# A change to a kernel

A Trainium2 kernel in raw Bass. Each change is traced through the code before it is run; then its result is given, and at the end why.

## The inputs

From the reference program:

~~~python
D_MODEL = 1024
BATCH = 1
SEQ = 256
DEPTH = 2
GRID_W = 64
CTX_LEN = 256
N_MIXERS = 3
N_MOD = 9
D_FF = 2816
MACARON_W = 0.5
NORM_EPS = 1e-6
NEG_INF = -1e9
DA_HEADS = 8
DA_HEAD_DIM = 64
DA_Q_BLOCK = 128
ROPE_BASE = 10000.0
ROPE_PAIRS = DA_HEAD_DIM // 4
NA_HEADS = 16
NA_HEAD_DIM = D_MODEL // NA_HEADS
NA_ROWS = 8
NA_COLS = 16
RW_HEAD = 64
RW_HEADS = D_MODEL // RW_HEAD
RW_DECAY_LORA = 64
RW_AAA_LORA = 64
RW_GATE_LORA = 160
RW_LN_EPS = 64e-5
RMS_EPS = 1e-6
Q_BLOCK = 128
MLA_HEADS = 4
MLA_NOPE = 64
MLA_ROPE = 32
MLA_V = 64
MLA_Q_LORA = 256
MLA_KV_LORA = 128
MLA_WIDTH = MLA_HEADS * MLA_V
ROPE_THETA = 10000.0
GDN_HEADS = 4
GDN_DK = 128
GDN_DV = 128
GDN_CONV = 4
GDN_CHUNK = 64
GDN_WIDTH = GDN_HEADS * GDN_DV
MOBA_HEADS = 4
MOBA_DH = 64
MOBA_BLOCK = 256
MOBA_TOPK = 3
MOBA_WIDTH = MOBA_HEADS * MOBA_DH
T5_BUCKETS = 32
T5_MAX_DIST = 2048
MIX_WIDTH = MLA_WIDTH + GDN_WIDTH + MOBA_WIDTH
IN_COLS = sum(IN_SIZES)
_drawn_inputs = setup_inputs
def setup_inputs(seed=0):
    out = dict(first_inputs(seed))
    for name, value in second_inputs(seed + 1).items():
        if name != "x":
            out[name + "_2"] = value
    return out
def setup_inputs(seed=0):
    import zlib
    import numpy as np
    out = dict(_drawn_inputs(seed))
    spreads = {}
    factors = {'da_subln_g': 3.15,
     'na_rpb': 5.884,
     'norm_w_2': 6.126,
     'mla_q_norm_2': 8.0,
     'mla_kv_norm_2': 8.0,
     'gdn_norm_w_2': 8.0,
     't5_table_2': 3.663,
     'final_norm_w_2': 2.808}
    for name, (base, spread) in spreads.items():
        noise = np.random.default_rng([zlib.crc32(name.encode()), seed]).standard_normal(out[name].shape)
        drawn = base * np.exp(spread * noise) if base else spread * noise
        out[name] = __import__('jax').numpy.asarray(drawn.astype(out[name].dtype))
    for name, factor in factors.items():
        out[name] = (out[name] * factor).astype(out[name].dtype)
    return out
~~~

## The kernel

This version passes the check below. Parts that the changes do not touch are left out, as marked.

~~~python
from contextlib import ExitStack, contextmanager
import numpy as np
import concourse.bass as bass
from concourse import mybir
F32 = mybir.dt.float32
F32R = mybir.dt.float32r
ALU = mybir.AluOpType
ACT = mybir.ActivationFunctionType
AX = mybir.AxisListType
P = 128
D = 1024
DC = D // P
CTX, SEQ = 256, 256
T = CTX + SEQ
TT = T // P
# ... lines 16 to 40 left out
CONST_COLS = {}
def _constants():
# ... lines 43 to 45 left out
    parts["ident"] = np.eye(P, dtype=f)
    parts["flip"] = np.eye(P, dtype=f)[::-1]
    parts["ones"] = np.ones((P, P), f)
# ... lines 49 to 71 left out
    parts["cos"], parts["sin"] = np.cos(a).astype(f), np.sin(a).astype(f)
# ... lines 73 to 81 left out
    c96, s96 = np.ones((P, SEQ), f), np.zeros((P, SEQ), f)
    for m in range(NOPE, MLA_QK):
        c96[m], s96[m] = np.cos(a2[(m - NOPE) % 16]), np.sin(a2[(m - NOPE) % 16])
# ... lines 85 to 100 left out
    for k, v in parts.items():
        CONST_COLS[k] = (at, at + v.shape[1])
        at += v.shape[1]
    return np.ascontiguousarray(np.concatenate(list(parts.values()), axis=1))
CONSTS = _constants()
class Tally:
    def __init__(self):
        self.n, self.term = 0, None
    def up(self, k=1):
        self.n += k
        return self.now()
    def now(self):
        return self.n if self.term is None else self.term + self.n
class Banks(Tally):
# ... lines 115 to 117 left out
    def take(self):
        bank = self.first + self.n % self.count
        free = self.n // self.count
        if self.turn is not None:
# ... lines 122 to 126 left out
        before = [t.n for t, _ in tallies]
# ... lines 128 to 139 left out
def build(nc, A, out, const, tab_dram, rows_dram):
    with ExitStack() as ctx:
        def sb(name, shape):
            return ctx.enter_context(nc.sbuf_tensor(name, shape, F32))
        def sem(name):
            return ctx.enter_context(nc.semaphore(name))
        banks = ctx.enter_context(nc.psum_tensor("banks", [P, 8, 512], F32))
        psum = [banks[:, b, :] for b in range(8)]
        hT = sb("hT", [P, DC, T])
        with nc.sbuf_tensor("scratch", [P, 2 * DC * T], F32) as scratch:
            pass
        uR = ctx.enter_context(nc.sbuf_tensor("uR", [P, 2, DC, T], F32R))
        with nc.sbuf_tensor("gR", [P, 2, F0, T], F32R) as gR:
            pass
        big = sb("big", [P, 24 * T])
        yT = sb("yT", [P, DC, T])
        wraw = sb("wraw", [P, 2, SLOT])
        wh = ctx.enter_context(nc.sbuf_tensor("wh", [P, 2, SLOT], F32R))
        wl = ctx.enter_context(nc.sbuf_tensor("wl", [P, 2, SLOT], F32R))
        cst = sb("cst", [P, CONSTS.shape[1]])
        vec = sb("vec", [P, 4, P])
        mod = sb("mod", [P, LAYERS, N_MOD * DC, 2])
        coefA = sb("coefA", [P, 6, DC, 2])
        coefG = sb("coefG", [P, 6, DC, 2])
# ... lines 164 to 171 stand in the diff
        prob = sb("prob", [P, 2, 2, T])
        probT = sb("probT", [P, 2, TT, P])
        maskb = sb("maskb", [P, 2, SEQ])
        probn = sb("probn", [P, 2, T])
        negm = sb("negm", [P, 2, 2, 2])
        rsum = sb("rsum", [P, 2, 2, 2])
        t5w = sb("t5w", [33, 5])
        galog = sb("galog", [P, LAYERS, 2, GH])
        gs = sb("gs", [P, 16, GN])
# ... lines 181 to 188 left out
        sqh = ada_buf[:, 256:256 + T]
        sums1 = maskb[:, 0, 0:8 * TT]
# ... lines 191 to 197 left out
        def c(name):
            a, b = CONST_COLS[name]
            return cst[:, a:b]
# ... lines 201 to 244 left out
        yflat = yT[:, :, :].rearrange("p a b -> p (a b)")
        cvo = three(piece(yflat, 12 * SEQ), 12)
        EG = three(piece(yflat, GH * P), GH)
        qg = EG
# ... lines 249 to 255 stand in the diff
            return vec[:, 0, (l * 6 + g) * DC:(l * 6 + g + 1) * DC]
        V_C, V_CC, V_NW = 96, 104, 112
        V_FIN, V_SUB, V_Q, V_KV, V_GN = 72, 80, 81, 85, 87
        x_in = sem("x_in")
# ... lines 260 to 283 left out
        small_full = sem("small_full")
# ... lines 285 to 297 left out
        diag_ready = sem("diag_ready")
        n_ready = sem("n_ready")
        ga_full = sem("ga_full")
# ... lines 301 to 367 left out
        block = ctx.enter_context(nc.Block())
        def da_items():
            for h in range(8):
                for t in range(TT):
# ... lines 372 to 376 left out
        def na_items():
            for p in range(NA_H // 2):
                for t in range(SEQ // P):
                    yield dict(
                        q=[bigc[64 * j:64 * j + 64, p, CTX + t * P:CTX + t * P + P] for j in range(2)],
                        k=[bigc[64 * j:64 * j + 64, 8 + p, :] for j in range(2)], pair=p, tile=t,
                        v=[[vtok[:, kt, (2 * p + j) * 64:(2 * p + j) * 64 + 64] for kt in range(TT)] for j in range(2)])
# ... lines 384 to 435 left out
        def hy_products():
            plan, uses, full = {}, [0] * 8, dict.fromkeys("wg", 0)
# ... lines 438 to 458 left out
        HP = hy_products()
# ... lines 460 to 481 left out
        def da_products():
            plan, uses, full, turn = {}, [0] * 8, 0, 0
# ... lines 484 to 493 left out
            for n in DA_STEPS:
                g, i = da_unit(n)
                if i is not None and n >= -5:
                    take(("unit", n), n + 10 if n < -4 else None)
                if da_rot(n) is not None:
                    take(("rot", n), 6 + n % 2 if n < 0 else None)
                for what, after in (("stats", 3), ("spread", 4)):
                    h = da_head(n, after)
                    if h is not None:
# ... lines 503 to 507 left out
        GA, GA_USES = da_products()
# ... lines 509 to 511 left out
        def na_products():
            plan, uses, full, turn = {}, list(GA_USES), GA["spread", 7][2], 0
            for m in range(-8, 24):
                bank = 6 if m == -6 else m + 10 if m < -4 else turn % 2
                turn += m >= -4
                full += 1
                plan["unit", m] = (bank, uses[bank], full)
                uses[bank] += 1
            return plan, uses
        NG, NG_USES = na_products()
# ... lines 522 to 536 left out
        def _(sp):
            sp.dma_start(cst[:, :], const).then_inc(const_in, 16)
# ... lines 539 to 553 left out
            sp.dma_start(stage[:, 0:2, :], A["ctx"][0].rearrange("(m p) n -> p m n", p=P)).then_inc(x_in, 16)
# ... lines 555 to 596 left out
            def cut(view, b, width, c0=0):
                if isinstance(b, int):
                    return view[:, :, c0 + b * width:c0 + (b + 1) * width]
                return view[:, :, bass.ds(b * width + c0, width)]
# ... lines 601 to 606 left out
            for st in run:
# ... lines 608 to 622 left out
                elif st == "na":
                    w = A["na_w_in"][0].rearrange("(k p) n -> p k n", p=P)
                    base = A["na_rpb"][0, 0, 0, 0:1]
                    def tables(hh):
                        for t in range(2):
                            for rr in range(2):
                                r = 2 * t + 1 - rr
                                at_ = base.offset + (hh * HH * RPB_R + NA_ROWS - 1 - r) * RPB_C + NA_COLS - GRID_W
                                src = bass.AP(tensor=base.tensor, offset=at_, ap=[[1, GRID_W], [RPB_R * RPB_C, HH], [1, SPAN]])
                                sp.dma_start(rawb[t][hh][64 * rr:64 * rr + 64], src).then_inc(rawb_in[hh], 16)
                    for b in range(12):
# ... lines 634 to 639 left out
                        elif b == 7:
                            src = bass.AP(tensor=tab_dram.tensor, offset=tab_dram.offset, ap=[[1, P], [TAB, 5], [1, SEQ]])
# ... lines 642 to 657 left out
                    for b in range(4):
                        block_in(b % 2, columns(w, DC, 256)(b % 2, b))
            sp.wait_ge(out_ready, 1)
            sp.dma_start(out[0].rearrange("(m p) n -> p m n", p=P), stage[:, 0:2, :]).then_inc(out_done, 16)
# ... lines 662 to 667 stand in the diff
            return (CTX, [1]) if st in ("ffn11", "na") else (0, [0, 1])
        def triple(st, k):
            return ring3[:, 0 if k == 0 else 1 + k % 2] if st.startswith("ffn") else bigc[:, 3 * k:3 * k + 3, :]
        SUB = {"ffn00": (0, 0), "da": (0, 1), "ffn01": (0, 2), "ffn10": (1, 0), "na": (1, 1), "ffn11": (1, 2)}
        ident, flip, ones, upto = c("ident"), c("flip"), c("ones"), c("upto")
        STEPS = MLA_QK ** -0.5
        @block.tensor
        def _(pe):
            gemm, small, opsum = Banks(0, 4), Banks(4, 2), Banks(6, 2)
            tl = {k: Tally() for k in ("u", "g", "w", "sq", "sum", "diag", "qkv", "v", "probn", "probT", "bias", "on",
                                       "vh", "aa", "ada", "adat", "p", "sq2")}
            mm = nc.tensor.matmul
            def ada_mul(w, landed, value, o=psum[6]):
# ... lines 681 to 685 left out
                for k in range(DC):
                    for j in range(4):
                        ins = mm(o[32 * j:32 * j + 32, 0:P], sc[:, k, :], w[:, k, j * P:j * P + P],
                                 start=(k == 0), stop=(k == DC - 1))
                ins.then_inc(ada_full, 1)
            def ada_turn(o=psum[7]):
# ... lines 692 to 696 left out
                nc.tensor.transpose(o[:, 0:P], adarow, ident).then_inc(ada_turned, 1)
# ... lines 698 to 702 left out
            def bank(pool, frees):
                b, full, free = pool.take()
# ... lines 705 to 709 left out
            def sbank():
                return bank(small, small_free)
            def stats(groups, nt):
                o = sbank()
                for g, parts in enumerate(groups):
                    for t in range(nt):
                        for k, a in enumerate(parts):
# ... lines 717 to 726 stand in the diff
                stats([[normsum[:, c0:T], yT[:, DC - 1, c0:T]]], (T - c0) // P)
                spread(T - c0)
            def postnorm(st, c0):
                total, last8 = triple(st, 0), triple(st, DC - 1)
                nt = (T - c0) // P
                pe.wait_ge(sum_ready, tl["sum"].up())
                stats([[total[:, a, c0:T]] for a in (0, 2, 1)], nt)
                pe.wait_ge(sq_ready, tl["sq"].up(DC))
                stats([[last8[:, 0, c0:T]]], nt)
                pe.wait_ge(p_ready, tl["p"].up())
                pe.wait_ge(sq2_ready, tl["sq2"].up(DC))
                stats([[last8[:, a, c0:T]] for a in (2, 1)], nt)
                spread(T - c0)
                spread(T - c0)
            def product3(o, parts):
                for n, (a, b, wait) in enumerate(parts):
                    if wait is not None:
# ... lines 744 to 746 left out
            def product_step(o, a, b, first, last):
                mm(o, a[0], b[0], start=first, stop=False)
                mm(o, a[0], b[1], start=False, stop=False)
                return mm(o, a[1], b[0], start=False, stop=last)
# ... lines 751 to 780 left out
            def da_heads():
# ... lines 782 to 785 left out
                def ga(*key):
                    slot, before, _ = GA[key]
                    if before:
                        pe.wait_ge(ga_free[slot], before)
                    return psum[slot]
                ws = [weights(b, DC, 256) for b in range(2)]
                w = ws[1]
                os = [ga("unit", n) for n in range(-8, -5)]
                for ins in together(os, ws, lambda k: both(u2, k), [u0 + 2 * (k + 1) for k in range(DC)]):
                    ins.then_inc(ga_full, 1)
                for n in DA_STEPS:
                    g, i = da_unit(n)
                    if i is not None:
                        if n >= -5 and i in (0, 2, 4):
                            w = weights((3 * g + i // 2) % 2, DC, 256)
                        if n >= -5:
                            o = ga("unit", n)
                        if i < 4:
                            j = i % 2
                            if n >= -5:
                                product3(o, [(both(w, k, slice(j * P, j * P + P)), both(u2, k), None)
                                             for k in range(DC)]).then_inc(ga_full, 1)
                        else:
                            t = i - 4
                            product3(o[:, 0:256], [(both(u2, k, slice(t * P, t * P + P)), both(w, k), None)
                                                   for k in range(DC)]).then_inc(ga_full, 1)
                        j = da_rot(n)
                        if j is not None:
                            pe.wait_ge(qkv_ready, qkv0 + 4 * g + j + 1)
                            o = ga("rot", n)
                            mm(o[:, 0:SEQ], c("rot"), bigc[:, 8 * (j // 2) + 2 * g + j % 2, CTX:T],
                               start=True, stop=True).then_inc(ga_full, 1)
                    h = da_head(n, 3)
                    if h is not None:
                        pe.wait_ge(sq_ready, tl["sq"].up())
                        o = ga("stats", h)
                        for t in range(TT):
                            ins = mm(o[:, t:t + 1], sqh[:, t * P:t * P + P], ones[:, 0:1], start=True, stop=True)
# ... lines 824 to 832 stand in the diff
                        if m % 4 == 0:
                            pe.wait_ge(rope_ready, m // 4 * 2 + 2)
                        if m >= 2:
                            pe.wait_ge(sc_free[m % 2], m // 2)
                        for j in range(2):
                            ins = mm(banks[:, 2 + m % 2 * 2 + j, 0:nk], it["q"][j], it["k"][j], start=True, stop=True)
                        ins.then_inc(sc_full, 1)
                    if 0 <= n < len(items):
# ... lines 841 to 843 left out
                        for kt in range(items[n]["nk"] // P):
                            ins = nc.tensor.transpose(psum[6][:, kt * P:kt * P + P], probn[:, n % 2, kt * P:kt * P + P],
                                                      ident)
                        ins.then_inc(tr_full, 1)
                    m = n - 1
                    if 0 <= m < len(items):
# ... lines 850 to 857 left out
                        for kt, v in enumerate(it["v"]):
                            ins = mm(psum[7][:, it["cols"]:it["cols"] + P], v, probT[:, m % 2, kt, :],
# ... lines 860 to 873 left out
                    if n in ADA_TAIL:
                        ada_turn(ga("turn", n))
                        ada_mul(adaw[-1], ada_in[-1], 16 * (ADA_TAIL.index(n) + 1), ga("ada", n))
# ... lines 877 to 880 left out
            def na_heads():
# ... lines 882 to 893 left out
                for ins in together([*os[0:2], os[2][:, 0:SEQ]], ws, lambda k: both(u2, k),
                                    [u0 + 2 * (k + 1) for k in range(DC)], lambda k: both(u2, k, slice(CTX, T))):
                    ins.then_inc(ga_full, 1)
                for m in NA_STEPS:
                    g, i = da_unit(m)
                    n, j = divmod(m, 2)
                    if i is not None and m >= -5:
# ... lines 901 to 903 left out
                        if i < 4:
                            a = CTX * (i // 2)
                            product3(o[:, 0:T - a], [(both(w, k, slice(i % 2 * P, i % 2 * P + P)), both(u2, k, slice(a, T)), None)
                                                     for k in range(DC)]).then_inc(ga_full, 1)
                        else:
                            t = i - 4
                            product3(o[:, 0:256], [(both(u2, k, slice(t * P, t * P + P)), both(w, k), None)
                                                   for k in range(DC)]).then_inc(ga_full, 1)
                    if j == 0 and 0 <= n - 1 < NA_N:
# ... lines 913 to 919 left out
                        for kt in range(TT):
                            for h in range(2):
                                ins = mm(psum[7][64 * h:64 * h + 64, it["tile"] * P:it["tile"] * P + P], it["v"][h][kt],
                                         probT[:, h, kt, :], start=(kt == 0), stop=(kt == TT - 1))
                        ins.then_inc(pv_done, 1)
                    if j == 0 and 0 <= n + 2 < NA_N:
# ... lines 926 to 929 left out
                        for h in range(2):
                            mm(banks[:, 2 + 2 * b + h, :], it["q"][h], it["k"][h], start=True, stop=False)
                        for h in range(2):
                            ins = mm(banks[:, 2 + 2 * b + h, CTX:T], flip, maskb[:, h, :], start=False, stop=True)
                        ins.then_inc(sc_full, 1)
                    if 0 <= n < NA_N:
# ... lines 936 to 938 left out
                        for kt in range(TT):
                            ins = nc.tensor.transpose(psum[6][:, kt * P:kt * P + P], prob[:, n % 2, j, kt * P:kt * P + P], ident)
# ... lines 941 to 958 left out
            def hybrid(l):
# ... lines 960 to 973 left out
                def four(o, pairs):
                    for h in range(GH):
                        parts = pairs(h)
                        for k, (a, b) in enumerate(parts):
                            ins = mm(o[:, h * P:h * P + P], a, b, start=(k == 0), stop=(k == len(parts) - 1))
                    ins.then_inc(hg_full, 1)
                def turned(o, src):
                    for h in range(GH):
                        ins = nc.tensor.transpose(o[:, h * P:h * P + P], src(h), ident)
                    ins.then_inc(hg_full, 1)
                for tok in HY_PE:
# ... lines 985 to 1019 left out
                    elif kind in ("Di", "Fd"):
# ... lines 1021 to 1023 left out
                        mm(o, ones, d, start=True, stop=True).then_inc(hg_full, 1)
# ... lines 1025 to 1031 left out
                    elif kind == "Cu":
                        pe.wait_ge(gate_set, l + 1)
                        o = take(*tok)
                        mm(o[:, 0:GN], upto, gs[:, 9, :], start=True, stop=True).then_inc(hg_full, 1)
# ... lines 1036 to 1118 left out
                    elif kind == "Md":
# ... lines 1120 to 1122 left out
                        mm(o[:, 0:SEQ], ones, d[:, 0:SEQ], start=True, stop=True).then_inc(hg_full, 1)
# ... lines 1124 to 1144 left out
                    elif kind == "Mv":
# ... lines 1146 to 1149 left out
                        mm(o, ckv[:, t * P:t * P + P], wukv[:, :], start=True, stop=True).then_inc(hg_full, 1)
# ... lines 1151 to 1182 left out
                    elif kind == "At":
                        i = at_[0]
                        nt = items[i]["tile"] + 1
# ... lines 1186 to 1234 left out
            ins.then_inc(small_full, 1)
# ... lines 1236 to 1244 left out
            mm(o[0:5, 0:TAB], t5w[:, :], c("hot")[0:33, :], start=True, stop=True).then_inc(small_full, 1)
# ... lines 1246 to 1311 left out
        def _(act):
# ... lines 1313 to 1316 left out
            def do(ins, *signals):
                ins.then_inc(act_step, 1)
                act.wait_ge(act_step, own.up())
                for s in signals:
                    act.sem_inc(s, 1)
            A_ = nc.scalar.activation
            def product(pool=None):
                pool = pool or gemm
                b, full, _ = pool.take()
                act.wait_ge(gemm_full if pool is gemm else small_full, full)
                return psum[b], (gemm_free if pool is gemm else small_free)[b - pool.first]
            def ada_load(carries, n, i):
                if carries:
                    l, c = divmod(n, N_MOD * D // ADA_N)
                    act.dma_start(adaw[ADA_HEAD - 1], ada_cols[l][:, :, bass.ds(i * ADA_N + c * ADA_N, ADA_N)]).then_inc(ada_in[ADA_HEAD - 1], 16)
# ... lines 1332 to 1366 left out
            def da_heads():
# ... lines 1368 to 1373 left out
                for n in DA_STEPS:
# ... lines 1375 to 1384 left out
                    if i is not None:
                        slot, _, full = GA["unit", n]
                        if i < 4:
                            act.wait_ge(ga_full, full)
                            do(A_(bigc[:, 8 * (i // 2) + 2 * g + i % 2, :], psum[slot], ACT.Copy, scale=1.0 if i // 2 else 0.125),
                               ga_free[slot], qkv_ready)
                        if i in (1, 3, 7):
                            act.wait_ge(ga_full, full)
# ... lines 1393 to 1418 left out
            def na_heads():
                negm0, probn0, pv0 = tl["negm"].n, tl["probn"].n, tl["pv"].n
                for m in NA_STEPS:
# ... lines 1422 to 1431 left out
                    if i is not None:
                        slot, _, full = NG["unit", m]
                        if i < 4:
                            act.wait_ge(ga_full, full)
# ... lines 1436 to 1440 left out
                        if i in (1, 3, 7):
                            act.wait_ge(ga_full, full)
# ... lines 1443 to 1454 left out
            def hybrid(l):
# ... lines 1456 to 1462 left out
                def product(full_sem, *key):
                    taken, _, full = HP[(l, *key)]
                    act.wait_ge(full_sem, full)
# ... lines 1466 to 1468 left out
                for tok in HY_ACT:
# ... lines 1470 to 1579 left out
                    elif kind == "At":
                        i = at_[0]
                        nt = items[i]["tile"] + 1
# ... lines 1583 to 1585 left out
                        do(A_(hprobT[:, i % 2, :, 0:nt, :], o.rearrange("p (h a n) -> p h a n", h=2, n=P)[:, :, 0:nt, :], ACT.Copy),
# ... lines 1587 to 1609 left out
            for st in run:
# ... lines 1611 to 1616 left out
                if st.startswith("ffn"):
                    w = T - c0
                    one = "p (a n) -> p a n"
                    for part, kc in enumerate((F0, FC - F0)):
                        carries = ada_parts(st)[part]
                        ada, n0 = [(tl["ada"], 1)] if carries else [], tl["ada"].n
                        with repeat(act, kc // 2, (gemm, 4), (own, 6 + len(ada)), (tl["g"], 2), (tl["gm"], 2), (tl["w0"], 32),
                                    (tl["w1"], 32), (tl["split"], 2), *ada) as i:
                            ada_load(carries, n0, i)
                            for s in range(2):
# ... lines 1627 to 1633 left out
                                do(A_(gR[:, 0, bass.ds(i * 2 + s, 1), c0:T], half[:, s:s + 1, 0:w], ACT.Copy), gh_ready)
                            if carries:
                                ada_out()
                        if part == 0:
                            with repeat(act, 2, (gemm, 4), (own, 8), (tl["w0"], 64), (tl["w1"], 64),
                                        (tl["split"], 4)) as i:
                                for b in range(4):
                                    o, free = product()
                                    do(A_(yT[:, bass.ds(i * 4 + b, 1), c0:T], o[:, 0:w].rearrange(one, a=1), ACT.Copy),
# ... lines 1643 to 1676 left out
        def _(pool):
            var = Tally()
            def root(n, a=0):
                pool.wait_ge(var_ready, var.up())
                nc.gpsimd.tensor_tensor(stat[:, 1, a:a + n], stat[:, 0, a:a + n], rep(lams[:, 7:8], n)[:, :, 0],
                                        ALU.pow).then_inc(root_ready, 1)
            root(TT, 4)
            for st in run:
                c0, streams = shape_of(st)
                if st == "da":
                    for h in range(8):
                        root(TT)
# ... lines 1689 to 1703 left out
        def _(dve):
            gemm, small = Banks(0, 4), Banks(4, 2)
            own = Tally()
            tl = {k: Tally() for k in ("root", "wide", "silu", "exp", "pv", "aa", "sq", "sq2", "copy", "split", "uh", "gh", "ada")}
            V = nc.vector
            def do(ins, *signals):
                ins.then_inc(vec_step, 1)
                dve.wait_ge(vec_step, own.up())
                for s in signals:
                    dve.sem_inc(s, 1)
            def product(pool=None):
                pool = pool or gemm
                b, full, _ = pool.take()
                dve.wait_ge(gemm_full if pool is gemm else small_full, full)
                return psum[b], (gemm_free if pool is gemm else small_free)[b - pool.first]
            def ada_add(o=psum[7], *free):
# ... lines 1720 to 1722 left out
                m = mods[:, 4 * n:4 * n + 4, :] if isinstance(n, int) else mods[:, bass.ds(n * 4, 4), :]
                do(V.tensor_tensor(m, m, o[:, 0:P].rearrange("p (a n) -> p a n", n=32)[:, :, 0:2], ALU.add),
                   ada_added, *free)
            def coef_in(l, sub):
                m = mod[:, l]
                do(stt(coefA[:, 3 * l + sub], m[:, (3 * sub + 1) * DC:(3 * sub + 2) * DC, :], 1.0,
                       wide(v_norm(l, 2 * sub), 2), ALU.add, ALU.mult))
            def coef_out(l, sub):
# ... lines 1731 to 1739 stand in the diff
                for k in range(DC - 1):
                    dve.wait_ge(sq_ready, tl["sq"].up())
                    if k == 0:
                        do(V.tensor_copy(normsum[:, c0:T], yT[:, 0, c0:T]))
                    else:
                        do(V.tensor_tensor(normsum[:, c0:T], normsum[:, c0:T], yT[:, k, c0:T], ALU.add))
                tl["sq"].up()
                dve.sem_inc(sum_ready, 1)
                nt, a = (T - c0) // P, 4 + c0 // P
# ... lines 1749 to 1755 stand in the diff
                    a = slice(s * CTX, s * CTX + SEQ)
                    if to in SUB:
                        l, sub = SUB[to]
                        scale = coefA[:, 3 * l + sub, k, s:s + 1]
# ... lines 1760 to 1762 left out
            def low(to, streams, k):
                for s in streams:
                    a = slice(s * CTX, s * CTX + SEQ)
                    dve.wait_ge(uh_ready, tl["uh"].up())
                    if to in SUB:
                        l, sub = SUB[to]
                        stt(uR[:, 1, k, a], yT[:, k, a], mod[:, l, 3 * sub * DC + k, s:s + 1],
                            uR[:, 0, k, a].bitcast(F32), ALU.add, ALU.subtract).then_inc(u_ready, 1)
                    else:
                        V.tensor_tensor(uR[:, 1, k, a], yT[:, k, a], uR[:, 0, k, a].bitcast(F32),
                                        ALU.subtract).then_inc(u_ready, 1)
# ... lines 1774 to 1781 left out
            def rest(s, n=SLOT):
                dve.wait_ge(w_hi, tl["split"].up())
                do(V.tensor_tensor(wl[:, s, 0:n], wraw[:, s, 0:n], wh[:, s, 0:n].bitcast(F32), ALU.subtract), w_lo)
# ... lines 1785 to 1788 left out
            def rest_half(j):
                b = tl["split"].n
                if b < len(SIZES) or j:
# ... lines 1792 to 1794 left out
                    do(V.tensor_tensor(wl[:, s, a], wraw[:, s, a], wh[:, s, a].bitcast(F32), ALU.subtract), *([w_lo] if j else []))
            def residual(st, c0, streams, chunk, to):
                l, sub = SUB[st]
                nt, old = (T - c0) // P, 4 + c0 // P
# ... lines 1799 to 1825 left out
                early, x, root = stat[:, 0, 8:8 + 3 * nt], stat[:, 0, 20:20 + nt], stat[:, 1, 0:nt]
                o, free = product(small)
                do(V.tensor_scalar(early[:, 0:nt], o[:, 0:nt], 1.0 / D, EPS, ALU.mult, ALU.add))
                do(V.tensor_copy(early[:, nt:3 * nt], o[:, nt:3 * nt]), free)
                o, free = product(small)
# ... lines 1831 to 1837 stand in the diff
                do(V.tensor_tensor(x, p2[:, nt:2 * nt], root, ALU.mult))
                do(stt(x, p2[:, 0:nt], 2.0, x, ALU.mult, ALU.add))
                do(V.tensor_tensor(x, x, root, ALU.mult))
                do(stt(x, x, 1.0 / D, stat[:, 0, old:old + nt], ALU.mult, ALU.add))
                do(V.tensor_scalar(stat[:, 0, old:old + nt], x, EPS, None, ALU.max), var_ready)
# ... lines 1843 to 1850 left out
                        n = own.up()
                    scaled.append(n)
                def add(k):
                    dve.wait_ge(vec_step, scaled[k])
# ... lines 1855 to 1861 stand in the diff
                rs, free2 = product(small)
                for k in range(DC):
                    dve.wait_ge(vec_step, added[k])
                    norm(to, c0, streams, k, rs)
# ... lines 1866 to 1872 left out
            def split_heads(k, c0):
                dve.wait_ge(uh_ready, tl["uh"].up())
                V.tensor_tensor(uR[:, 1, k, c0:T], bigc[:, k, c0:T], uR[:, 0, k, c0:T].bitcast(F32),
                                ALU.subtract).then_inc(on_ready, 1)
            obank = [0]
            def da_heads():
                items = list(da_items())
                exp0, pv0 = tl["exp"].n, tl["pv"].n
                for n in DA_STEPS:
# ... lines 1882 to 1897 left out
                    if h is not None:
                        slot, _, full = GA["spread", h]
                        dve.wait_ge(ga_full, full)
                        do(stt(bigc[:, h, :], bigc[:, h, :], lams[:, 6:7], psum[slot]), ga_free[slot], head_ready)
                    h = da_head(n, 2)
                    if h is not None:
                        dve.wait_ge(pv_done, pv0 + 4 * h + 4)
                        do(V.tensor_copy(bigc[:, h, :], psum[7]), o_taken, o_ready)
# ... lines 1906 to 1912 stand in the diff
                            dve.wait_ge(ga_full, full)
                            do(V.tensor_copy(vtok[:, i - 4, g * 256:g * 256 + 256], psum[slot][:, 0:256]), ga_free[slot], v_ready)
                        j = da_rot(n)
                        if j is not None:
                            slot, _, full = GA["rot", n]
                            x = bigc[:, 8 * (j // 2) + 2 * g + j % 2, CTX:T]
                            dve.wait_ge(ga_full, full)
                            do(V.tensor_tensor(half[:, 0, 0:SEQ], psum[slot][:, 0:SEQ], c("sin"), ALU.mult), ga_free[slot])
                            do(V.tensor_tensor(x, x, c("cos"), ALU.mult))
# ... lines 1922 to 1925 left out
                    if h is not None:
                        slot, _, full = GA["stats", h]
                        es = sums1[:, h * TT:(h + 1) * TT]
                        do(stt(es, es, EPS, es))
                        dve.wait_ge(ga_full, full)
                        do(stt(stat[:, 0, 0:TT], psum[slot][:, 0:TT], 1.0 / P, es, ALU.mult, ALU.add), ga_free[slot], var_ready)
# ... lines 1932 to 1941 left out
            def na_heads():
                items = list(na_items())
                exp0, pv0 = tl["exp"].n, tl["pv"].n
                def tables(n):
# ... lines 1946 to 1951 left out
                    raw = bass.AP(tensor=raw.tensor, offset=raw.offset,
                                  ap=[raw.ap[0], [T if t and 2 * p >= HH else SPAN, 2], [RPB_C, ROWS], [1, GRID_W]])
                    def over(name):
                        a = c(name)
                        return bass.AP(tensor=a.tensor, offset=a.offset, ap=[a.ap[0], [0, 2], [0, ROWS], [1, GRID_W]])
                    x = maskb[:, :, :].rearrange("p h (r n) -> p h r n", r=ROWS)
                    do(V.tensor_tensor(x, raw, over("win"), ALU.mult))
                    do(V.tensor_tensor(x, x, over("notwin"), ALU.add), bias_ready)
                for m in NA_STEPS:
# ... lines 1961 to 1979 left out
                    if i is not None:
                        if i >= 4:
                            slot, _, full = NG["unit", m]
                            dve.wait_ge(ga_full, full)
# ... lines 1984 to 1992 left out
            def hybrid(l):
# ... lines 1994 to 2000 left out
                def product(full_sem, *key):
                    taken, _, full = HP[(l, *key)]
                    dve.wait_ge(full_sem, full)
# ... lines 2004 to 2010 left out
                def level(m):
                    a = CONST_COLS["lowT"][0] + m * P
                    return rep(cst[:, a:a + P], GH)
                def statistics(o, free, means):
                    for a, e, at_, inv, eps in means:
                        do(V.tensor_scalar(stat[:, 0, a:e], o[:, at_:at_ + e - a], inv, eps, ALU.mult, ALU.add))
                    dve.sem_inc(free, 1)
                    dve.sem_inc(var_ready, 1)
                for tok in HY_DVE:
# ... lines 2020 to 2030 left out
                    elif kind == "Ga":
                        dve.wait_ge(we_done, count(l, HY_ACT, "We", 11))
                        do(V.tensor_tensor(g2(3), gs[:, 0:2, GH:2 * GH], rep(galog[:, l, 1, :], 2), ALU.add))
# ... lines 2034 to 2040 left out
                    elif kind in ("Di", "Fd", "Md"):
                        a, nt, d = hy_diag(tok)
# ... lines 2043 to 2047 left out
                        do(V.tensor_tensor(d[:, 0:nt * P].rearrange("p (a n) -> p a n", n=P), rep(ident, nt),
                                           wide(stat[:, 1, a:a + nt], P), ALU.mult), hd_ready)
# ... lines 2050 to 2054 left out
                    elif kind == "Gb":
                        dve.wait_ge(gate_exp, l + 1)
                        do(V.tensor_tensor(gs[:, 5, :], gs[:, 5, :], gs[:, 6, :], ALU.add))
                        do(stt(g2(9), g2(5), -1.0, rep(gs[:, 8, 0:GH], 2)))
                        do(V.tensor_copy(gB, wide(gs[:, 9, :], P)), gate_set)
# ... lines 2060 to 2064 left out
                    elif kind == "Cb":
                        t = at_[0]
                        o, free = product(hg_full, *tok)
                        for h in range(GH):
                            n = 4 * t + h
                            do(stt(DTm[:, n, :], o[:, h * P:h * P + P], gs[:, 10, n:n + 1], c("future"), ALU.subtract,
                                   ALU.add))
                        if t == 0:
                            do(V.tensor_tensor(gs[:, 11, 0:GH], by_head(o)[:, :, P - 1], gs[:, 10, 0:GH], ALU.subtract), free)
                        dve.sem_inc(decay_in, 1)
                    elif kind == "KK":
# ... lines 2076 to 2080 left out
                        do(V.tensor_tensor(x, x, rep(c("strict"), 4), ALU.mult), low_ready)
# ... lines 2082 to 2090 left out
                    elif kind == "Dv":
# ... lines 2092 to 2094 left out
                        do(V.tensor_tensor(ktok, ktok, wide(gs[:, 11, 0:GH], P), ALU.mult))
                        do(V.tensor_tensor(vtk, vtk, wide(gs[:, 2, :], P), ALU.mult), scaled_set)
                    elif kind == "TL":
                        t = at_[0]
                        o, free = product(hg_full, *tok)
                        do(V.tensor_tensor(Ym[:, 4 * t:4 * t + 4, :], by_head(o), wide(gs[:, 2, 4 * t:4 * t + 4], P), ALU.mult),
                           free, ym_ready)
                    elif kind == "Xa":
                        a = slice(4 * at_[0], 4 * at_[0] + 4)
                        do(V.tensor_tensor(Xm[:, a, :], Ym[:, a, :], rep(c("low0"), GH), ALU.mult))
                        do(stt(Xm[:, a, :], Xm[:, a, :], -1.0, rep(ident, GH), ALU.mult, ALU.add), x0_ready)
                    elif kind == "Xt":
# ... lines 2107 to 2109 left out
                        do(stt(XT[:, a, :], XT[:, a, :], -1.0, rep(ident, GH), ALU.mult, ALU.add), xt0_ready)
# ... lines 2111 to 2118 left out
                    elif kind == "P":
                        m, t = at_
                        a = slice(4 * t, 4 * t + 4)
                        taken, _, full = HP[(l, *tok)]
                        if m < LEVELS - 1:
                            dve.wait_ge(hg_full, full - 1)
                            do(V.tensor_tensor(Xm[:, a, :], Xm[:, a, :], by_head(psum[taken[0]]), ALU.subtract),
                               hb_free[taken[0]], x_ready)
                        dve.wait_ge(hg_full, full)
                        do(V.tensor_tensor(XT[:, a, :], XT[:, a, :], by_head(psum[taken[-1]]), ALU.subtract),
                           hb_free[taken[-1]], xt_ready, *([x_ready] if m == LEVELS - 1 else []))
                    elif kind == "F":
                        o, free = product(hg_full, *tok)
                        x = Rm[:, 4:8, :]
                        do(V.tensor_tensor(x, by_head(o), wide(gs[:, 13, 4:8], P), ALU.mult), free)
# ... lines 2134 to 2155 left out
                    elif kind == "Mr":
# ... lines 2157 to 2160 left out
                        do(V.tensor_tensor(tmp, two(o[0:MLA_QK, :]), rep(c("sin96")[0:MLA_QK, :], 2), ALU.mult), free)
                        do(V.tensor_tensor(x, x, rep(c("cos96")[0:MLA_QK, :], 2), ALU.mult))
                        do(V.tensor_tensor(x, x, tmp, ALU.add), mr_ready)
                    elif kind == "Mp":
# ... lines 2165 to 2167 left out
                        do(V.tensor_tensor(mk[64:96, :, :], rep(half[64:96, 0, 0:SEQ], 4), rep(half[64:96, 1, 0:SEQ], 4),
# ... lines 2169 to 2189 left out
                    elif kind == "V":
                        k = at_[0]
                        dve.wait_ge(uh_ready, tl["uh"].up())
                        V.tensor_tensor(uR[:, 1, k:k + 2, CTX:T], yc[:, k:k + 2, :],
                                        uR[:, 0, k:k + 2, CTX:T].bitcast(F32), ALU.subtract).then_inc(u_ready, 1)
# ... lines 2195 to 2202 left out
                            do(V.tensor_tensor(x, x, two(o), ALU.add), free, h_ready, h_ready)
            dve.sem_inc(g_ready, 2)
            do(V.memset(ada_buf[:, 0:DC * 32], 0.0))
            do(V.memset(lams[:, 7:8], -0.5))
# ... lines 2207 to 2212 stand in the diff
            dve.sem_inc(vec_ready, 1)
            for l in range(LAYERS):
                do(V.tensor_copy(mod[:, l], wide(vec[:, 1 + l, 0:N_MOD * DC], 2)))
            for k in range(DC):
# ... lines 2217 to 2227 left out
            do(V.tensor_tensor(lams[:, 4:5], lams[:, 3:4], lams[:, 2:3], ALU.subtract))
# ... lines 2229 to 2235 left out
            for st in run:
# ... lines 2237 to 2240 left out
                if st.startswith("ffn"):
                    w = T - c0
                    for part, kc in enumerate((F0, FC - F0)):
                        ada = [(tl["ada"], 1)] if ada_parts(st)[part] else []
                        with repeat(dve, kc // 2, (gemm, 4), (own, 6 + len(ada)), (tl["silu"], 2), (tl["gh"], 2),
                                    (tl["split"], 2), *ada) as i:
                            for s in range(2):
# ... lines 2248 to 2256 left out
                                k = bass.ds(i * 2 + s, 1)
                                do(V.tensor_tensor(gR[:, 1, k, c0:T], half[:, s:s + 1, 0:w],
                                                   gR[:, 0, k, c0:T].bitcast(F32), ALU.subtract), g_ready)
# ... lines 2260 to 2298 left out
INS = ["x", "c", "ctx", "c_ctx", "ada_w", "ada_b", "norm_g", "ffn_w_in", "ffn_w_out", "da_w_in", "da_w_out",
# ... lines 2300 to 2319 left out
~~~

## The check

Each version is built for the chip and then run in the instruction-level simulator with its race detector on. The run must end, and the outputs must be finite and agree with the reference within bounds. A version can fail by a data race, a semaphore race, a deadlock, NaN or inf, wrong values, a read of memory that it has not written, or a refusal by the build. The simulator fills memory that was never written with NaN and refuses most reads of bytes that still belong to an earlier tile.

## Change 1, to the kernel above

~~~diff
--- before.py
+++ after.py
@@ -164,8 +164,9 @@
         lams = sb("lams", [P, 8])
         warm = sb("warm", [P, 1])
         stat = sb("stat", [P, 2, 32])
-        diag = sb("diag", [P, T])
         half = sb("half", [P, 2, T])
+        rootR = ctx.enter_context(nc.sbuf_tensor("rootR", [P, 2, 2 * TT], F32R))
+        identR = ctx.enter_context(nc.sbuf_tensor("identR", [P, P], F32R))
         with nc.sbuf_tensor("ada_buf", [P, 768 + DC * ADA_N], F32) as ada_buf:
             pass
         brev = sb("brev", [P, 5, SEQ])
@@ -249,7 +250,7 @@
         S1 = three(piece(yflat, GH * P), GH)
         hprob = probn[:, :, :].rearrange("p s (h n) -> p s h n", h=2)
         hprobT = probT[:, :, :, :].rearrange("p s (h a) n -> p s h a n", h=2)
-        diags = [diag[:, :], maskb[:, :, :].rearrange("p a n -> p (a n)")]
+        diags = [sqh, maskb[:, :, :].rearrange("p a n -> p (a n)")]
         prt = prob[:, :, :, :].rearrange("p a b t -> p (a b t)")
         oraw = three(prt[:, 0:GH * SEQ], GH)
         def v_norm(l, g):
@@ -662,6 +663,9 @@
             sp.wait_ge(out_done, 16)
         def rep(ap, m):
             return bass.AP(tensor=ap.tensor, offset=ap.offset, ap=[ap.ap[0], [0, m], ap.ap[1]])
+        def column(j, t):
+            a = rootR[:, j, t:t + 1]
+            return bass.AP(tensor=a.tensor, offset=a.offset, ap=[a.ap[0], [0, P]])
         def wide(ap, m):
             return bass.AP(tensor=ap.tensor, offset=ap.offset, ap=[ap.ap[0], ap.ap[1], [0, m]])
         def shape_of(st):
@@ -717,10 +721,13 @@
                             ins = mm(o[:, g * nt + t:g * nt + t + 1], a[:, t * P:t * P + P], ones[:, 0:1],
                                      start=(k == 0), stop=(k == len(parts) - 1))
                 ins.then_inc(small_full, 1)
-            def spread(n):
+            def spread(n, o=None, full=small_full):
                 pe.wait_ge(diag_ready, tl["diag"].up())
-                o = sbank()
-                mm(o[:, 0:n], ones, diag[:, 0:n], start=True, stop=True).then_inc(small_full, 1)
+                o = sbank() if o is None else o
+                for t in range(n // P):
+                    for j in range(2):
+                        ins = mm(o[:, t * P:t * P + P], column(j, t), identR[:, :], start=(j == 0), stop=(j == 1))
+                ins.then_inc(full, 1)
             def prenorm(c0):
                 pe.wait_ge(sum_ready, tl["sum"].up())
                 pe.wait_ge(sq_ready, tl["sq"].up(DC))
@@ -824,9 +831,7 @@
                         ins.then_inc(ga_full, 1)
                     h = da_head(n, 4)
                     if h is not None:
-                        pe.wait_ge(diag_ready, tl["diag"].up())
-                        o = ga("spread", h)
-                        mm(o, ones, diag[:, :], start=True, stop=True).then_inc(ga_full, 1)
+                        spread(T, ga("spread", h), ga_full)
                     m = n + 2
                     if 0 <= m < len(items):
                         it, nk = items[m], items[m]["nk"]
@@ -1731,9 +1736,9 @@
                 m = mod[:, l]
                 do(stt(coefG[:, 3 * l + sub], m[:, (3 * sub + 2) * DC:(3 * sub + 3) * DC, :], 1.0 if sub == 1 else 0.5,
                        wide(v_norm(l, 2 * sub + 1), 2)))
-            def diagonal(a, nt):
-                do(V.tensor_tensor(diag[:, 0:nt * P].rearrange("p (a n) -> p a n", n=P), rep(ident, nt),
-                                   wide(stat[:, 1, a:a + nt], P), ALU.mult), diag_ready)
+            def two_parts(a, nt):
+                do(V.tensor_copy(rootR[:, 0, 0:nt], stat[:, 1, a:a + nt]))
+                do(V.tensor_tensor(rootR[:, 1, 0:nt], stat[:, 1, a:a + nt], rootR[:, 0, 0:nt].bitcast(F32), ALU.subtract), diag_ready)
             def stt(out_, in0, scalar, in1, op0=ALU.mult, op1=ALU.mult):
                 return V.scalar_tensor_tensor(out=out_, in0=in0, scalar=scalar, in1=in1, op0=op0, op1=op1)
             def own_norm(c0):
@@ -1749,7 +1754,7 @@
                 o, free = product(small)
                 do(V.tensor_scalar(stat[:, 0, a:a + nt], o[:, 0:nt], 1.0 / D, EPS, ALU.mult, ALU.add), free, var_ready)
                 dve.wait_ge(root_ready, tl["root"].up())
-                diagonal(a, nt)
+                two_parts(a, nt)
                 return product(small)
             def norm(to, c0, streams, k, rs):
                 for s in streams:
@@ -1831,7 +1836,7 @@
                 do(stt(stat[:, 0, 0:nt], o[:, 0:nt], 1.0 / D, early[:, 0:nt], ALU.mult, ALU.add), free, var_ready)
                 rest_half(0)
                 dve.wait_ge(root_ready, tl["root"].up())
-                diagonal(0, nt)
+                two_parts(0, nt)
                 o, free = product(small)
                 p2 = early[:, nt:3 * nt]
                 do(V.tensor_tensor(p2, p2, o[:, 0:2 * nt], ALU.add), free)
@@ -1855,7 +1860,7 @@
                     V.tensor_tensor(hT[:, k, c0:T], hT[:, k, c0:T], yT[:, k, c0:T], ALU.add).then_inc(vec_step, 1)
                     added.append(own.up())
                 dve.wait_ge(root_ready, tl["root"].up())
-                diagonal(old, nt)
+                two_parts(old, nt)
                 scale(0)
                 scale(1)
                 add(0)
@@ -1906,7 +1911,7 @@
                     h = da_head(n, 4)
                     if h is not None:
                         dve.wait_ge(root_ready, tl["root"].up())
-                        diagonal(0, TT)
+                        two_parts(0, TT)
                     if i is not None:
                         if i >= 4:
                             slot, _, full = GA["unit", n]
@@ -2207,6 +2212,7 @@
             do(V.memset(t5w[0:32, 4:5], 0.0))
             do(V.memset(t5w[32:33, :], 1.0), t5_set)
             o, free = product(small)
+            do(V.tensor_copy(identR[:, :], ident))
             for j, r in enumerate((128, 89, 72, 96)):
                 do(V.tensor_copy(vec[:, j, 0:r], o[:, j * P:j * P + r]))
             dve.sem_inc(free, 1)
~~~

### Trace

1. The diff, hunk by hunk.
 - SBUF: `diag` [P,512] F32 goes. `rootR` [P,2,8] and `identR` [P,128], both F32R, arrive. Per partition 2048 bytes leave and 64+512 arrive, so the total shrinks.
 - `diags[0]`, the hybrid layers' diagonal buffer, changes from `diag` to `sqh`.
 - `column(j, t)`: a step-0 view of one `rootR` column, 128 wide.
 - `spread`: per 128-column tile, two matmuls `column(j, t)` by `identR`, with a selectable bank and semaphore.
 - DA spread: an inline matmul becomes `spread(T, ga("spread", h), ga_full)`.
 - `diagonal` becomes `two_parts`, two DVE writes, signal on the second; four call sites follow.
 - `identR` is copied from `ident` at start-up.

2. Value of the new product. A matmul computes `lhsT.T @ rhs`. With lhsT[k,m] = root[k,t] and rhs the identity, out[m,n] = root[n,t], the same as `ones` by a diagonal. For T=512, t runs 0..3 and fills columns 0:128, 128:256, 256:384, 384:512 of one bank; for 256 columns t is 0,1. The high part is the F32R copy; the low part subtracts it through `.bitcast(F32)`. The sum restores the root closely, so the numbers hold here.

3. Does `start=(j == 0)` on tile t=1 spoil tile t=0 in the same bank? The Trainium skill's PSUM page states that `first_mm` clears only bits, over the whole 2 KiB bank in the written quadrants, and leaves data. Tile 0 has had both of its parts by then, and the j loop is innermost. No open group is cut.

4. Semaphores of `spread`. One `then_inc(full, 1)` follows the loop, on the last matmul, so each call still adds one. `diag_ready` is raised once per `two_parts`, on the second `do`, and `tl["diag"].up()` is called once per spread. In DA the argument `ga("spread", h)` is evaluated first, so its `ga_free` wait precedes the `diag_ready` wait. The old order was the reverse; the free comes from an earlier use of the slot and does not hang on this spread. No cycle shows.

5. DVE hazards in `two_parts`. The first `do` ends in `dve.wait_ge(vec_step, own.up())`, so `rootR[:, 0]` is complete before the subtraction reads it. Each `do` raises `own` by one itself. In `residual` the adds raise `vec_step` without a wait and record `own.up()`; the next `do` waits for a total that includes them. The printed call sites lie outside the counted `repeat(dve, ...)` bodies, so their declared strides stand.

6. Could `rootR` be overwritten while PE reads it? In `residual`, `two_parts(0, nt)` is followed by `o, free = product(small)`, a wait on the finished spread, before `two_parts(old, nt)`; that one is followed by `rs, free2 = product(small)`. The prenorm site ends in `return product(small)`. In DA the consumer waits `ga_full` for `GA["spread", h]`, ahead in the loop body of the next head's `two_parts`. The exact step offset of that consumer is left out.

7. `identR`: written by `do(V.tensor_copy(identR[:, :], ident))` after `product(small)`, whose PE transposes already used `ident`. Every PE read of `identR` follows a later `diag_ready` from DVE. No unwritten read. A step-0 F32R stationary operand: the Trainium skill does not say that it is barred; the listed column-step range includes 0.

8. `sqh` in its new role. `sqh = ada_buf[:, 256:256 + T]` covers floats 256..767 of `ada_buf`. That tensor is closed at once by `pass`, so the next allocation reuses its address, as `scratch`/`uR` and `gR`/`big` do. The next is `brev` [P,5,256]. A size check: `ada_mul` slices four P-wide pieces, so ADA_N is 512 and `ada_buf` is 768+4096 = 4864 floats; `brev` 1280 + `prob` 2048 + `probT` 1024 + `maskb` 512 = 4864. So `sqh` is exactly `brev[:, 1:3, :]`.

9. Is `brev` live when `diags[0]` is written? In SP's "na" branch, at `b == 7`, a DMA reads `ap=[[1, P], [TAB, 5], [1, SEQ]]` from `tab_dram`: 128 x 5 x 256, exactly the shape of `brev`. Its destination line is left out, but no other printed buffer has that shape. The table comes from `t5w`, five columns, and serves the hybrid layers, which come after "na". The old use of `sqh`, squares in DA, ended before this load. The old `diag` lay outside `ada_buf`.

10. The new writer. For "Di", "Fd", "Md" DVE does `V.tensor_tensor(d[:, 0:nt * P]..., rep(ident, nt), ...)`, with `d` from `hy_diag`, which draws on `diags`. With nt=4 it replaces all of `brev[:, 1]` and `brev[:, 2]`, with nt=2 `brev[:, 1]`, by a diagonal matrix. That destroys two of the bias rows.

11. What orders this write against the table's load and readers? The DVE wait lines before it (2043 to 2047) and the PE score lines are left out. The printed signal `hd_ready` lets PE read `d` after the write; it does not make DVE wait for PE reads of `brev`, or for completion of the load DMA. The old protocol had no reason to carry such a wait, because the buffers were disjoint. Norm tokens and attention tokens ("At") share the interleaved lists HY_PE and HY_DVE. Should every pair happen to be ordered, the biases would still be wrong.

12. Weighing. The spread rewrite, its counts and its start-up hold on the printed lines. The fault is the move of `diags[0]` onto `sqh`, which aliases the live T5 table. The detector is expected to meet an unordered pair on those bytes before values are compared; wrong values are the second possibility. The unseen destination and wait lines leave some room for a pass.

Verdict before the run: it fails with a data race (chance of passing: 24 in 100).

### Result

The version read memory that it had not written, or went out of bounds.

~~~text
RuntimeError: Attempt to read data for sbuf tensor brev (id: 27) accessed memory that's potentially conflicting with
  - ada_buf (line 170, 
~~~

## Trying a fix

Steps 8 to 10 found it: `diags[0]` became `sqh`, floats 256 to 767 of `ada_buf`, so the read of `brev` (id 27) meets bytes last written through `ada_buf`. The printed message is cut after `line 170`. A repair needs T floats per partition that are dead during the hybrid layers.

~~~diff
--- before.py
+++ after.py
@@ -159,7 +159,10 @@
         cst = sb("cst", [P, CONSTS.shape[1]])
         vec = sb("vec", [P, 4, P])
+        with nc.sbuf_tensor("hdiag", [P, T], F32) as hdiag:
+            pass
         mod = sb("mod", [P, LAYERS, N_MOD * DC, 2])
         coefA = sb("coefA", [P, 6, DC, 2])
         coefG = sb("coefG", [P, 6, DC, 2])
+        hdiag_pad = sb("hdiag_pad", [P, 32])
         lams = sb("lams", [P, 8])
         warm = sb("warm", [P, 1])
@@ -251,5 +254,5 @@
         hprob = probn[:, :, :].rearrange("p s (h n) -> p s h n", h=2)
         hprobT = probT[:, :, :, :].rearrange("p s (h a) n -> p s h a n", h=2)
-        diags = [sqh, maskb[:, :, :].rearrange("p a n -> p (a n)")]
+        diags = [hdiag[:, :], maskb[:, :, :].rearrange("p a n -> p (a n)")]
         prt = prob[:, :, :, :].rearrange("p a b t -> p (a b t)")
         oraw = three(prt[:, 0:GH * SEQ], GH)
~~~

`hdiag` covers `mod`, `coefA`, `coefG` and the pad: 288 + 96 + 96 + 32 = 512 floats, with two layers. Those coefficients belong to the stages in `SUB`, likely all finished before the hybrid layers, so `brev` stays whole. The pad costs 128 of the 1472 bytes saved, so space holds. The risks are a left-out late reader of `mod` or `coefG`, and a race in the new spread that this fault hid. A pass is likelier than not. Chance of passing: 77 in 100.

The patched version passed the check.

The pass confirms that `hdiag` fits, that `brev` stays whole, and that the two-part `spread`, kept in full, runs clean; the patched version was not run on a chip. The patch cures the fault and gives up 128 of the 1472 bytes saved. That `mod`, `coefA` and `coefG` are dead in the hybrid layers was a guess at left-out lines; the run met no stale read. No other printed place needs mending.

## Why change 1 failed

The deciding rule is in the stated check: the simulator refuses most reads of bytes that still belong to an earlier tile. Before the change `diag` had bytes of its own, so hybrid diagonals never touched `brev`. Which instruction reads is not printed; a score-bias read is likely. On a chip, a bias row replaced by a diagonal of roots would be harm by the code's own layout, provided the load precedes the write, an order not printed.

The trace in hindsight. Steps 8 to 10 reached the cause. Step 12 chose the wrong symptom: "The detector is expected to meet an unordered pair on those bytes before values are compared". It never tested the third outcome, the refused read. The two names, `ada_buf` closed by `pass` and `brev` opened after it, showed before the run that a read of `brev[:, 1:3, :]` after the diagonal's write would be refused even if it was well ordered, unless the table had been loaded again in between.

Step 11 inferred missing order from waits that are left out ("The old protocol had no reason to carry such a wait"); no run shows a race there. Its close, "the biases would still be wrong", holds only for a read that follows the diagonal's write with no load of the table in between; order alone can also put every read first. Step 10 is loose in "by a diagonal matrix": the write lays 128-wide diagonals side by side, two in 256 floats for nt=2 and four in 512 floats for nt=4. The overwriting that it names stands.

The risks closed in steps 2 to 7 concern lines the patched version keeps. Step 6 gives one false reason, "a wait on the finished spread": the `product(small)` after `two_parts(0, nt)` collects the third `stats` of `postnorm`, whose `o[:, 0:2 * nt]` is added into `p2`. `postnorm` fills the small banks five times and the printed lines of `residual` take four, so the wait on the first spread lies in lines left out.

To carry over. When a scratch view is redirected to a tensor whose `with` block ends in `pass`, work out which later tensor occupies those bytes and whether it is read afterwards under its own name.
